# A change to a kernel

A Trainium2 kernel in raw Bass for eight cores. Each change is traced through the code before it is run; then its result is given, and at the end why.

## The inputs

From the reference program:

~~~python
D_MODEL = 1024
BATCH = 8
SEQ = 2048
DEPTH = 1
DEC_BATCH = 128
DEC_SEQ = 1
PAST_LEN = 16384
PAGE_SIZE = 128
D_A = D_MODEL
G_A = 8
D_B = D_MODEL
G_B = 8
DG_B = D_B // G_B
CHUNK = 128
CONV_W = 3
D_FF = 2816
P_DIM = 256
N_IN = 3 * D_A + 2 * D_B + 2 * D_MODEL
EPS = 1e-6
kernel_name = "hybrid_shortconv_gmlp_convffn_step"
def setup_inputs(seed: int = 0) -> dict:
    key = jax.random.key(seed)
    ks = jax.random.split(key, 24)
    f32 = jnp.float32
    def nrm(k, shape, scale):
        return jax.random.normal(k, shape, f32) * scale
    def gain(k, shape):
        return 1.0 + 0.05 * jax.random.normal(k, shape, f32)
    return {
        "x_prompt": nrm(ks[0], (BATCH, SEQ, D_MODEL), 1.0),
        "x_sample": nrm(ks[1], (DEC_BATCH, DEC_SEQ, D_MODEL), 1.0),
        "p_prompt": nrm(ks[2], (DEPTH, BATCH, SEQ, P_DIM), 1.0),
        "p_sample": nrm(ks[3], (DEPTH, DEC_BATCH, DEC_SEQ, P_DIM), 1.0),
        "state_conv_a": nrm(ks[4], (DEPTH, DEC_BATCH, CONV_W - 1, D_A), 1.0),
        "state_conv_ffn": nrm(ks[5], (DEPTH, DEC_BATCH, CONV_W - 1, 2 * D_FF), 1.0),
        "g_mix": gain(ks[6], (DEPTH, D_MODEL)),
        "w_in": nrm(ks[7], (DEPTH, D_MODEL, N_IN), D_MODEL ** -0.5),
        "w_conv_a": nrm(ks[8], (DEPTH, CONV_W, D_A), CONV_W ** -0.5),
        "w_out_a": nrm(ks[9], (DEPTH, D_A, D_MODEL), D_A ** -0.5),
        "g_v": gain(ks[10], (DEPTH, D_B)),
        "w_spatial": nrm(ks[11], (DEPTH, G_B, CHUNK, CHUNK), CHUNK ** -0.5),
        "b_spatial": 1.0 + 0.05 * jax.random.normal(ks[12], (DEPTH, G_B, CHUNK), f32),
        "w_out_b": nrm(ks[13], (DEPTH, D_B, D_MODEL), D_B ** -0.5),
        "w_o": nrm(ks[14], (DEPTH, D_MODEL, D_MODEL), 0.5 * D_MODEL ** -0.5),
        "g_ffn": gain(ks[15], (DEPTH, D_MODEL)),
        "w_up": nrm(ks[16], (DEPTH, D_MODEL, 2 * D_FF), D_MODEL ** -0.5),
        "w_conv_ffn": nrm(ks[17], (DEPTH, CONV_W, 2 * D_FF), CONV_W ** -0.5),
        "w_down": nrm(ks[18], (DEPTH, D_FF, D_MODEL), 0.5 * D_FF ** -0.5),
        "g_ple": gain(ks[19], (DEPTH, D_MODEL)),
        "w_ple_gate": nrm(ks[20], (DEPTH, D_MODEL, D_MODEL), D_MODEL ** -0.5),
        "w_ple": nrm(ks[21], (DEPTH, P_DIM, D_MODEL), P_DIM ** -0.5),
        "g_final": gain(ks[22], (D_MODEL,)),
    }
~~~

## The kernel

This version passes the check below. Parts that the changes do not touch are left out, as marked.

~~~python
import contextlib
import itertools
import numpy as np
import concourse.bass as bass
import concourse.mybir as mybir
from concourse.bass_utils import run_bass_kernel_spmd
F32 = mybir.dt.float32
BF16 = mybir.dt.bfloat16
AF = mybir.ActivationFunctionType
ALU = mybir.AluOpType
D = 1024
SEQ = 2048
NS = 16
# ... lines 14 to 16 left out
EPS = 1e-6
NCORES = 8
TT = 1040
# ... lines 20 to 44 left out
ITEMS = slab_items()
ITEM_W = {"w256": 256, "w512": 512, "ple": 1024}
ITEM_OFF = list(itertools.accumulate([128 * nk * ITEM_W[kind] for kind, _, _, nk, _ in ITEMS], initial=0))
NWPK = ITEM_OFF[-1]
class Sig:
    def __init__(self, book, name, step):
        self.sem, self.book, self.name, self.step, self.n = book.es.enter_context(book.nc.semaphore(name)), book, name, step, 0
    def up(self, *key):
        self.n += self.step
        self.book.counted[(self.name,) + key] = self.n
        return self.step
    def at(self, *key):
        return self.book.count((self.name,) + key)
# ... lines 58 to 60 left out
    def sig(self, name):
        return Sig(self, name, 1)
    def dma(self, name):
        return Sig(self, name, 16)
# ... lines 65 to 68 left out
        self.n, self.i, self.held, self.now, self.of, self.before = n, 0, set(), {}, {}, {}
    def fixed(self, name, s, n=1):
        self.of[name] = s
        self.before[name] = [self.now.get(b) for b in range(s, s + n)]
        for b in range(s, s + n):
            self.now[b] = name
    def half(self, name, s, k):
        self.of[name] = s
        self.before.setdefault(name, [None, None])[k] = self.now.get(s + k)
        self.now[s + k] = name
    def turn(self, name, n=1, hold=False):
        s = self.i % self.n
        while s + n > self.n or any(b in self.held for b in range(s, s + n)):
            s = (s + 1) % self.n
        self.i = (s + n) % self.n
        if hold:
            self.held.add(s)
        self.fixed(name, s, n)
    def let(self, name):
        self.held.discard(self.of[name])
# ... lines 89 to 95 left out
def up_order(p, cp):
# ... lines 97 to 103 left out
        return [(0, "a", 0), (0, "a", 1), (0, "b", 0), (0, "b", 1), "E0", "S0", (1, "a", 0), (1, "a", 1), (1, "b", 0), (1, "b", 1), "E1", "S1"]
# ... lines 105 to 112 stand in the diff
        for j in range(8):
# ... lines 114 to 136 left out
        if p == 1:
# ... lines 138 to 144 stand in the diff
            s.turn(("tg", p, t))
            if p == 1 and t == 3:
# ... lines 147 to 165 stand in the diff
        for t in range(8):
            s.turn(("n1", p, t), hold=True)
# ... lines 168 to 182 left out
            s.turn(("ss", 2))
# ... lines 184 to 200 stand in the diff
            s.turn(("yl", 0))
            s.turn(("yl", 1))
# ... lines 203 to 226 stand in the diff
            for what in "xcb":
# ... lines 228 to 260 left out
        for half in range(2):
# ... lines 262 to 270 left out
        for t in range(8):
            s.fixed(("g", p, t), 2 * (q % 3), 2)
            s.fixed(("e", p, t), 2 * ((q + 1) % 3), 2)
# ... lines 274 to 281 stand in the diff
                s.fixed(("n", 3), 7)
        if p == 0:
            v(1, 0, 8)
# ... lines 285 to 292 stand in the diff
def plan_ring():
    place, now, ptr = [], {}, 0
    for i, (kind, _, _, _, _) in enumerate(ITEMS + ITEMS):
# ... lines 296 to 308 left out
WIDES, ROWS, BANKS, PLACE, STAT = plan_wides(), plan_rows(), plan_banks(), plan_ring(), plan_stats()
class Items:
    def __init__(self):
# ... lines 312 to 317 left out
        self.up = [[next(n) for _ in range(2)] for _ in range(11)]
        self.dn = [[next(n) for _ in range(3)] for _ in range(2)]
        self.g = [next(n) for _ in range(2)]
# ... lines 321 to 329 stand in the diff
def build(known):
    nc = bass.Bass("TRN2", target_bir_lowering=False)
    def din(name, shape):
# ... lines 333 to 339 stand in the diff
    g_v = din("g_v", [D]); g_ffn = din("g_ffn", [D]); g_ple = din("g_ple", [D]); g_final = din("g_final", [D])
    wpk_d = din("wpk", [NWPK])
# ... lines 342 to 347 left out
    with es:
        def sb(name, shape, dt):
            return es.enter_context(nc.sbuf_tensor("s_" + name, list(shape), dt))
        h = sb("h", [128, 8, D], F32)
        hs = sb("hs", [128, 8, NS], F32)
        xn = sb("xn", [128, 8, TT], BF16)
# ... lines 354 to 357 left out
        us = R1[:, 9216 + 8 * TT:9216 + 16 * TT].rearrange("p (k t) -> p k t", k=8)
# ... lines 359 to 361 left out
        xst = [R1f[:, top - D:top]] + [R1f[:, 4608 + (t - 1) * D:4608 + t * D] for t in range(1, 8)]
# ... lines 363 to 366 left out
        idb = sb("idb", [128, 128], BF16)
        ones = sb("ones", [128, 128], BF16)
# ... lines 369 to 378 left out
        sfT = sb("sfT", [128, NS, 2, 44], F32)
        sacca = sb("sacca", [128, 8, NS], F32)
# ... lines 381 to 386 stand in the diff
        xnbs = [sb(f"xnb{i}", [128, 1024], BF16) for i in range(6)]
# ... lines 388 to 391 left out
        sig, dma = book.sig, book.dma
# ... lines 393 to 411 stand in the diff
        st_ca, st_cas, st_cf, st_cfs, st_ys = dma("st_ca"), dma("st_cas"), dma("st_cf"), dma("st_cfs"), dma("st_ys")
        st_yl = [dma("st_yl0"), dma("st_yl1")]
        def gcols(gi):
            return cols1[:, gi * 8:gi * 8 + 8]
# ... lines 416 to 419 left out
        def wide(*name):
            return wides[WIDES.of[name]]
        def row(*name):
            return xnbs[ROWS.of[name]]
        def bank(name, k=0):
            s = BANKS.of[name] + k
            return PS[:, s * 512:(s + 1) * 512]
# ... lines 427 to 429 left out
        def ss(name, rows=128):
            return st_ss[0:rows, STAT[name]:STAT[name] + 1]
        def rr(name, rows=128):
            return st_r[0:rows, STAT[name]:STAT[name] + 1]
        def item(p, i):
            kind, _, _, nk, _ = ITEMS[i]
            s, n, _ = PLACE[p * NIT + i]
            flat = ring[:, s:s + n, :].rearrange("p a b -> p (a b)")[:, 0:nk * ITEM_W[kind]]
            return flat.rearrange("p (k n) -> p k n", k=nk), flat
        def landed(p, i):
            s = l_w[PLACE[p * NIT + i][0]]
            return s.sem, s.at(p, i)
        def item_done(p, i):
# ... lines 443 to 460 left out
                    return (pe_ds, (half, q)) if p and q < 2 else (pe_dn, (p, half, 7, q))
# ... lines 462 to 469 stand in the diff
                return [(d_ab, a + (len(blocks_of(a[0])) - 1,))]
# ... lines 471 to 491 left out
        def row_done(name):
            kind, a = name[0], name[1:]
            if kind in ("v", "y", "yl"):
# ... lines 495 to 504 stand in the diff
        def bank_done(name):
# ... lines 506 to 513 stand in the diff
            if kind == "u":
# ... lines 515 to 542 left out
        def freed(plan, done, name, k=None):
            former = plan.before[name] if k is None else plan.before[name][k:k + 1]
            out = {}
            for use in former:
                for s, key in done(use) if use is not None else []:
                    out[s.name] = (s.sem, max(s.at(*key), out.get(s.name, (None, 0))[1]))
            return list(out.values())
        def pe_program(e):
            def group(out, pairs, start=True, stop=True):
                n = len(pairs)
                for k, (lhsT, rhs) in enumerate(pairs):
                    ins = e.matmul(out, lhsT=lhsT, rhs=rhs, start=start and k == 0, stop=stop and k == n - 1)
                return ins
            def turn_tile(name, src):
                pzb = bank(name).bitcast(BF16)
                for sem, n in freed(BANKS, bank_done, name):
                    e.wait_ge(sem, n)
                for k in range(8):
                    ins = e.transpose(out=pzb[:, k * 128:(k + 1) * 128], in_=src[:, k * 128:(k + 1) * 128], identity=idb[:, :])
                ins.then_inc(pe_tp.sem, pe_tp.up(*name))
            def value(p, half, t):
                wv, _ = item(p, IT.v[half])
                rows = NS if t == 8 else 128
# ... lines 566 to 572 stand in the diff
                e.wait_ge(a_ss.sem, a_ss.at(which))
                for sem, n in freed(BANKS, bank_done, ("n", which)):
# ... lines 575 to 592 stand in the diff
                blocks = blocks_of(p)
                nb = len(blocks)
                for jp in range(4):
                    for u in range(2):
                        j = 2 * jp + u
                        for w, what in enumerate("xcb"):
                            wv, _ = item(p, IT.mix[jp][w])
# ... lines 600 to 605 stand in the diff
                for jp in range(4):
                    wu, _ = item(p, IT.u[jp])
                    e.wait_ge(*landed(p, IT.u[jp]))
# ... lines 609 to 676 left out
                            turn_tile(("tp1", p, t), row("n1", p, t))
# ... lines 678 to 685 left out
                            for sem, v in freed(BANKS, bank_done, ("us", c)):
# ... lines 687 to 702 left out
                                        e.wait_ge(d_ev.sem, d_ev.at("tp1", p, t))
                            for sem, v in freed(BANKS, bank_done, ("up", p, c, ab_), q):
# ... lines 705 to 746 left out
                for t in range(8):
# ... lines 748 to 750 left out
                    for op, half in ((0, 0), (1, 0), (0, 1), (1, 1)) if last else ((0, 0), (0, 1), (1, 0), (1, 1)):
# ... lines 752 to 757 left out
                        else:
                            if t == 0 and half == 0:
                                e.wait_ge(*landed(p, IT.ple))
                                e.wait_ge(l_p.sem, l_p.at(p))
                            for sem, v in freed(BANKS, bank_done, ("e", p, t), half):
# ... lines 763 to 771 stand in the diff
                        for sem, v in freed(BANKS, bank_done, ("is",)):
                            e.wait_ge(sem, v)
                        pz = bank(("is",))
# ... lines 775 to 777 left out
                        ins.then_inc(pe_is.sem, pe_is.up())
                    if p == 1 and t == 4:
                        sample_sums(3)
                if p == 0:
# ... lines 782 to 796 stand in the diff
        def act_program(e):
            def square(src, junk, name, rows=128):
                e.activation(out=junk, in_=src, func=AF.Square, scale=1.0 / 32.0, accum_out=ss(name, rows)).then_inc(a_sq.sem, a_sq.up(*name))
            def norm_square(name, src):
                for sem, v in freed(ROWS, row_done, name):
                    e.wait_ge(sem, v)
                square(src, row(*name)[:, :], name)
            def sample_square(which):
                for sem, v in freed(ROWS, row_done, ("ss", which)):
                    e.wait_ge(sem, v)
                sq3 = row("ss", which)[:, 0:8 * NS].rearrange("p (k s) -> p k s", k=8)
# ... lines 808 to 816 stand in the diff
                    e.wait_ge(a_v.sem, a_v.at(p, 1, t))
                    square(vn3[0:rows, t, :], row("v", p, t)[0:rows, :], ("v", p, t), rows)
# ... lines 819 to 827 stand in the diff
            for p in range(2):
# ... lines 829 to 877 left out
                            e.copy(out=dst, in_=bank(("us", c))[:, 0:2 * NS].rearrange("p (a s) -> p a s", a=2)).then_inc(a_us.sem, a_us.up(c))
# ... lines 879 to 896 left out
                for half in range(2):
                    for grp in range(2):
                        for q in range(3):
                            if q == 2 and half == 1:
                                for t in range(grp * 4, grp * 4 + 4):
                                    e.wait_ge(d_hd.sem, d_hd.at(p, 1, t))
                                    norm_square(("n2", p, t), h[:, t, :])
# ... lines 904 to 909 stand in the diff
                def out_square(t):
                    for sem, v in freed(ROWS, row_done, ("y", p, t)):
# ... lines 912 to 914 left out
# ... lines 915 to 926 stand in the diff
# ... lines 927 to 941 left out
                    e.wait_ge(pe_g.sem, pe_g.at(p, t, 1))
# ... lines 943 to 952 stand in the diff
                        e.wait_ge(pe_is.sem, pe_is.at())
                        e.activation(out=wide("st")[:, 0:128], in_=bank(("is",))[:, 0:128], func=AF.Tanh, scale=0.5).then_inc(a_ist.sem, a_ist.up())
# ... lines 955 to 966 stand in the diff
                        value(1, 1, t)
        def dve_program(e):
            def turned(name, gi, tile):
                e.wait_ge(pe_tp.sem, pe_tp.at(*name))
                e.tensor_tensor(out=xn[:, :, tile * 128:(tile + 1) * 128], in0=bank(name).bitcast(BF16).rearrange("p (k t) -> p k t", k=8),
                                in1=bc_last(gcols(gi), 128), op=ALU.mult).then_inc(d_ev.sem, d_ev.up(*name))
            def norm_row(name, src, gains=None):
                e.wait_ge(g_r.sem, g_r.at(*name))
                out = row(*name)[:, :]
                if gains is None:
                    e.tensor_scalar_mul(out=out, in0=src, scalar1=rr(name)).then_inc(d_row.sem, d_row.up(*name))
                else:
                    e.scalar_tensor_tensor(out=out, in0=src, scalar=rr(name), in1=gbc[:, :], op0=ALU.mult, op1=ALU.mult).then_inc(
                        d_row.sem, d_row.up(*name))
# ... lines 981 to 996 left out
            def sample_norm(which, gi, out=None):
# ... lines 998 to 1001 left out
                e.tensor_tensor(out=t3, in0=hs[:, :, :], in1=bc_mid(rsS[:, 1, :], 8), op=ALU.mult).then_inc(d_fin.sem, d_fin.up(which, 0))
                e.wait_ge(d_fin.sem, d_fin.at(which, 0))
                e.tensor_tensor(out=t3 if out is None else out, in0=t3, in1=bc_last(gcols(gi), NS), op=ALU.mult).then_inc(
# ... lines 1005 to 1022 stand in the diff
                for j in range(8):
                    tx, cx = wide("tx", p, j), wide("cx", p, j)
                    for sem, v in freed(WIDES, wide_done, ("cx", p, j)):
# ... lines 1026 to 1089 left out
                for i in range(8):
                    for bi, (c0, n) in enumerate(blocks):
                        ta = wide("ta", p, i, bi)
                        for w, (gate, what) in enumerate((("ga", "ya"), ("gb", "yb"))):
                            th = ta[:, w * 512:w * 512 + n]
                            e.wait_ge(a_tanh.sem, a_tanh.at(p, i, bi, gate))
                            e.wait_ge(pe_gate.sem, pe_gate.at(p, i, bi, what))
                            e.scalar_tensor_tensor(out=th, in0=th, scalar=1.0, in1=bank(("gate", p, i, bi, what))[:, 0:n],
# ... lines 1098 to 1105 stand in the diff
                        e.wait_ge(l_gain.sem, l_gain.at("ffn", p))
# ... lines 1107 to 1187 left out
                def out_scale(t):
                    tg = wide("tg", p, t)
                    e.wait_ge(g_r.sem, g_r.at("y", p, t))
                    if p == 0 and t == 0:
# ... lines 1192 to 1197 stand in the diff
                        for half in range(2):
                            hc = slice(half * 512, (half + 1) * 512)
                            e.wait_ge(a_it.sem, a_it.at(p, t, half))
# ... lines 1201 to 1224 left out
                    elif p == 1 and t == 6:
# ... lines 1226 to 1233 stand in the diff
                        tg = wide("st")[:, 0:128]
                        e.wait_ge(a_ist.sem, a_ist.at())
                        e.scalar_tensor_tensor(out=tg, in0=tg, scalar=1.0, in1=bank(("is",))[:, 128:256], op0=ALU.add, op1=ALU.mult).then_inc(
# ... lines 1237 to 1241 left out
                    if p == 1 and t == 5:
# ... lines 1243 to 1252 stand in the diff
            gone = set()
            def load_items():
# ... lines 1255 to 1270 left out
            def power(name, eps, rows=128):
                e.wait_ge(a_sq.sem, a_sq.at(*name))
                e.tensor_tensor(out=ss(name, rows), in0=ss(name, rows), in1=epsc[0:rows, eps:eps + 1], op=ALU.add).then_inc(g_eps.sem, g_eps.up(*name))
                e.wait_ge(g_eps.sem, g_eps.at(*name))
                e.tensor_tensor(out=rr(name, rows), in0=ss(name, rows), in1=mhalf[0:rows, 0:1], op=ALU.pow).then_inc(g_r.sem, g_r.up(*name))
            def sample_power(which):
                e.wait_ge(d_rs.sem, d_rs.at(which))
                e.tensor_tensor(out=rsS[:, 1, :], in0=rsS[:, 0, :], in1=mhalf[:, :], op=ALU.pow).then_inc(g_rs.sem, g_rs.up(which))
# ... lines 1279 to 1293 stand in the diff
                power(("v", 0, t), 0)
            release(0, *IT.v)
            for p in range(2):
# ... lines 1297 to 1353 left out
                for half in range(2):
                    for grp in range(2):
                        for q in range(3):
# ... lines 1357 to 1359 left out
                            if p == 0 and half == 0 and (grp, q) == (1, 0):
# ... lines 1361 to 1366 stand in the diff
                        release(p, *IT.g, IT.ple)
# ... lines 1368 to 1383 left out
                    if p == 0 or t < 4:
                        e.wait_ge(d_im.sem, d_im.at(p, t, 1))
                        e.tensor_tensor(out=tg[:, 0:D], in0=tg[:, 0:D], in1=h[:, t, :], op=ALU.add).then_inc(g_ia.sem, g_ia.up(p, t))
                    if p == 0 and t > 0:
                        power(("y", p, t - 1), 1)
# ... lines 1389 to 1400 stand in the diff
                    load_items()
# ... lines 1402 to 1404 left out
        def sp_program(e):
# ... lines 1406 to 1414 stand in the diff
                e.wait_ge(d_row.sem, d_row.at(*name))
                e.dma_start_transpose(out=xn[:, :, tile * 128:(tile + 1) * 128], in_=row(*name)[:, :]).then_inc(l_tr[tile].sem, l_tr[tile].up(*name))
# ... lines 1417 to 1438 stand in the diff
            for sem, v in freed(WIDES, wide_done, ("tri",)):
                e.wait_ge(sem, v)
            e.dma_start(out=wide("tri")[:, 0:128], in_=tri_d[:, :]).then_inc(l_tri.sem, l_tri.up())
            e.dma_start(out=bbcw[:, :], in_=b_spatial.rearrange("j t -> (j t)").partition_broadcast(128)).then_inc(l_bb.sem, l_bb.up())
            e.dma_start(out=saT[:].rearrange("p s r j -> p (s r j)"), in_=sa_d[:, :]).then_inc(l_sa.sem, l_sa.up())
# ... lines 1444 to 1449 stand in the diff
                    put(("ob", 8), cvs_d[:, :], wide("ob", 8)[0:NS, 0:D])
# ... lines 1451 to 1462 left out
                if p == 1:
                    e.wait_ge(a_carry.sem, a_carry.at(p, 43))
# ... lines 1465 to 1479 stand in the diff
                if p == 0:
# ... lines 1481 to 1509 left out
    _, known = build(None)
    nc, _ = build(known)
# ... lines 1512 to 1518 left out
def make_in_maps(x_prompt, x_sample, p_prompt, p_sample, state_conv_a, state_conv_ffn,
# ... lines 1520 to 1535 left out
    for c in range(NCORES):
# ... lines 1537 to 1542 stand in the diff
        d["sa"] = f(by(state_conv_a[0, sl])); d["sf"] = f(by(state_conv_ffn[0, sl]))
# ... lines 1544 to 1566 left out
~~~

## The check

Each version is built for the chip and then run in the instruction-level simulator with its race detector on. The run must end, and the outputs must be finite and agree with the reference within bounds. A version can fail by a data race, a semaphore race, a deadlock, NaN or inf, wrong values, a read of memory that it has not written, or a refusal by the build. The simulator fills memory that was never written with NaN and refuses most reads of bytes that still belong to an earlier tile.

## Change 1, to the kernel above

~~~diff
--- before.py
+++ after.py
@@ -105,8 +105,6 @@
     return [(0, "a", 0), (0, "a", 1), (0, "b", 0), (0, "b", 1), "E0", (1, "a", 0), (1, "a", 1), (1, "b", 0), (1, "b", 1), "E1"]
 def plan_wides():
     s = Slots(8)
-    for t in range(8):
-        s.turn(("hj", t))
     s.turn(("ws",), hold=True)
     s.turn(("tri",), hold=True)
     for p in range(2):
@@ -138,7 +136,10 @@
             s.turn(("sc", 0))
             s.turn(("sc", 1))
         else:
+            for t in range(8):
+                s.turn(("xr", t))
             s.turn(("sn", 0))
+            s.turn(("rb",), hold=True)
         for t in range(8):
             if p == 1 and t == 1:
                 s.turn(("sn", 2))
@@ -147,19 +148,13 @@
                 s.turn(("st",))
             if p == 1 and t == 4:
                 s.turn(("sn", 3))
+        if p == 0:
+            s.let(("rb",))
     return s
 def plan_rows():
     s = Slots(6)
-    s.turn(("n0", 0), hold=True)
-    s.turn(("n0", 1), hold=True)
-    s.let(("n0", 0))
-    s.let(("n0", 1))
-    s.turn(("n0", 2), hold=True)
-    for t in range(8):
-        if t + 3 < 8:
-            s.turn(("n0", t + 3), hold=True)
-        if t + 2 < 8:
-            s.let(("n0", t + 2))
+    for k in range(8):
+        s.turn(("q0", k))
     for t in range(8):
         s.turn(("v", 0, t))
     for p in range(2):
@@ -184,17 +179,10 @@
         for t in range(8):
             if t > 0:
                 s.turn(("y", p, t - 1))
-            if p == 0 and t > 0:
-                s.turn(("nx", t - 1), hold=True)
-            if p == 0 and t > 2:
-                s.let(("nx", t - 3))
             if p == 1 and t == 3:
                 s.turn(("ss", 3))
         if p == 0:
-            s.turn(("nx", 7), hold=True)
             s.turn(("y", 0, 7))
-            for t in (5, 6, 7):
-                s.let(("nx", t))
             for t in v_tiles(1, 1):
                 s.turn(("v", 1, t))
         else:
@@ -203,24 +191,20 @@
     return s
 def plan_banks():
     s = Slots(8)
-    n_tp = 0
     n_v = 0
-    def tp(name):
-        nonlocal n_tp
-        n_tp += 1
-        s.fixed(name, 6 + n_tp % 2)
     def v(p, half, t):
         nonlocal n_v
         s.fixed(("v", p, half, t), n_v % 6)
         n_v += 1
-    tp(("tp0", 0))
-    tp(("tp0", 1))
-    for t in range(8):
-        v(0, 0, t)
-        if t + 2 < 8:
-            tp(("tp0", t + 2))
-    for t in range(8):
-        v(0, 1, t)
+    for t in range(6):
+        s.fixed(("v", 0, 0, t), t)
+    s.fixed(("st",), 6)
+    s.fixed(("v", 0, 0, 6), 7)
+    s.fixed(("v", 0, 0, 7), 0)
+    s.fixed(("bc", 0), 6)
+    s.fixed(("bc", 1), 1)
+    for t, b in enumerate((2, 3, 4, 5, 7, 0, 2, 3)):
+        s.fixed(("v", 0, 1, t), b)
     for p in range(2):
         nb = len(blocks_of(p))
         for j in range(8):
@@ -274,8 +258,6 @@
             q += 2
             if p == 1 and t == 1:
                 s.fixed(("n", 2), 7)
-            if p == 0 and t > 2:
-                tp(("tpx", t - 3))
             if p == 1 and t == 3:
                 s.fixed(("is",), 7)
             if p == 1 and t == 4:
@@ -285,8 +267,6 @@
             v(1, 0, 0)
             for t in range(1, 8):
                 v(1, 0, t)
-                if t in (1, 3, 4):
-                    tp(("tpx", {1: 5, 3: 6, 4: 7}[t]))
             for t in v_tiles(1, 1):
                 v(1, 1, t)
     return s
@@ -321,9 +301,13 @@
         self.ple = next(n)
 IT = Items()
 NIT = len(ITEMS)
+NEXT_STATS = {(0, 1, 0): (0, 1), (0, 1, 1): (2, 3), (0, 1, 2): (4, 5), (1, 0, 0): (6, 7)}
 def bc_mid(ap, reps):
     p = [list(x) for x in ap.ap]
     return bass.AP(ap.tensor, ap.offset, [p[0], [0, reps], p[1]])
+def bc_col(ap):
+    p = [list(x) for x in ap.ap]
+    return bass.AP(ap.tensor, ap.offset, [p[0], [0, 128]])
 def bc_last(ap, reps):
     p = [list(x) for x in ap.ap]
     return bass.AP(ap.tensor, ap.offset, [p[0], p[1], [0, reps]])
@@ -333,7 +317,8 @@
         return nc.dram_tensor(name, list(shape), F32, kind="ExternalInput").ap()
     def dout(name, shape):
         return nc.dram_tensor(name, list(shape), F32, kind="ExternalOutput").ap()
-    x_d = din("x", [SEQ, D])
+    x_d = din("x", [SEQ, D]); xt_d = din("xt", [2, 128, 8, 1024])
+    scr_d = nc.dram_tensor("scr", [1024], F32, kind="Internal").ap()
     xs_d = din("xs", [128, 8 * NS]); p_d = din("p", [128, 2, SEQ]); ps_d = din("ps", [128, 2, NS])
     sa_d = din("sa", [128, NS * 2 * 8]); sf_d = din("sf", [128, NS * 2 * 44])
     cst_d = din("cst", [128, NCST]); tri_d = din("tri", [128, 128])
@@ -381,6 +366,7 @@
         saccf = sb("saccf", [128, 44, NS], F32)
         st_ss = sb("st_ss", [128, 96], F32)
         st_r = sb("st_r", [128, 96], F32)
+        hilo = sb("hilo", [128, 2, 8], BF16)
         mhalf = sb("mhalf", [128, NS], F32)
         epsc = sb("epsc", [128, 2], F32)
         rsS = sb("rsS", [128, 2, NS], F32)
@@ -393,19 +379,24 @@
         pe_tp, pe_v, pe_mix, pe_u, pe_sp, pe_sd = sig("pe_tp"), sig("pe_v"), sig("pe_mix"), sig("pe_u"), sig("pe_sp"), sig("pe_sd")
         pe_gate, pe_o, pe_os, pe_n, pe_up, pe_us = sig("pe_gate"), sig("pe_o"), sig("pe_os"), sig("pe_n"), sig("pe_up"), sig("pe_us")
         pe_dn, pe_ds, pe_g, pe_e, pe_is = sig("pe_dn"), sig("pe_ds"), sig("pe_g"), sig("pe_e"), sig("pe_is")
+        pe_st, pe_bc = sig("pe_st"), sig("pe_bc")
         a_sq, a_v, a_x, a_tap0, a_u, a_tanh = sig("a_sq"), sig("a_v"), sig("a_x"), sig("a_tap0"), sig("a_u"), sig("a_tanh")
         a_tap2, a_carry, a_gelu, a_us, a_ss, a_gs = sig("a_tap2"), sig("a_carry"), sig("a_gelu"), sig("a_us"), sig("a_ss"), sig("a_gs")
-        a_it, a_ist, a_nx = sig("a_it"), sig("a_ist"), sig("a_nx")
+        a_it, a_ist, a_q = sig("a_it"), sig("a_ist"), sig("a_q")
         d_id, d_row, d_ev, d_cx, d_tap, d_taps, d_ab = sig("d_id"), sig("d_row"), sig("d_ev"), sig("d_cx"), sig("d_tap"), sig("d_taps"), sig("d_ab")
         d_vn, d_vo, d_ws, d_ts, d_us, d_uss, d_sacc = sig("d_vn"), sig("d_vo"), sig("d_ws"), sig("d_ts"), sig("d_us"), sig("d_uss"), sig("d_sacc")
         d_y, d_ho, d_hs, d_rs, d_fin, d_corr, d_conv = sig("d_y"), sig("d_ho"), sig("d_hs"), sig("d_rs"), sig("d_fin"), sig("d_corr"), sig("d_conv")
         d_sc, d_as, d_hd, d_im, d_ia, d_out, d_ist = sig("d_sc"), sig("d_as"), sig("d_hd"), sig("d_im"), sig("d_ia"), sig("d_out"), sig("d_ist")
+        d_xg, d_hl, d_xn = sig("d_xg"), sig("d_hl"), sig("d_xn")
         g_set, g_eps, g_r, g_cm, g_ca, g_sa, g_m = sig("g_set"), sig("g_eps"), sig("g_r"), sig("g_cm"), sig("g_ca"), sig("g_sa"), sig("g_m")
         g_act, g_ia, g_rs, g_s0 = sig("g_act"), sig("g_ia"), sig("g_rs"), sig("g_s0")
         l_cst, l_gain, l_ws, l_tri, l_bb = dma("l_cst"), dma("l_gain"), dma("l_ws"), dma("l_tri"), dma("l_bb")
         l_sa, l_sf, l_xs, l_gf, l_p, l_ps = dma("l_sa"), dma("l_sf"), dma("l_xs"), dma("l_gf"), dma("l_p"), dma("l_ps")
         l_h = [dma(f"l_h{t}") for t in range(8)]
         l_xst = [dma(f"l_xst{t}") for t in range(8)]
+        l_xr = [dma(f"l_xr{t}") for t in range(8)]
+        l_v = [dma(f"l_v{i}") for i in range(6)]
+        l_scr, l_rb = dma("l_scr"), dma("l_rb")
         l_tr = [dma(f"l_tr{t}") for t in range(8)]
         l_w = [dma(f"l_w{s}") for s in range(8)]
         st_w = [dma(f"st_w{b}") for b in range(8)]
@@ -462,8 +453,10 @@
             return pe_e, (p, 7, 1)
         def wide_done(name):
             kind, a = name[0], name[1:]
-            if kind == "hj":
-                return [(a_sq, ("n0",) + a)]
+            if kind == "xr":
+                return [(a_sq, ("nx",) + a)]
+            if kind == "rb":
+                return [(d_xn, (1, 1))]
             if kind in ("ws", "tri"):
                 return [(d_ws, ())]
             if kind == "tx":
@@ -495,10 +488,8 @@
                 return [(a_sq, name)]
             if kind == "ss":
                 return [(pe_n, a)]
-            if kind == "n0":
-                return [(pe_tp, ("tp0",) + a)]
-            if kind == "nx":
-                return [(pe_tp, ("tpx",) + a)]
+            if kind == "q0":
+                return [(pe_st, a)]
             if kind == "n1" and a[1] >= 6:
                 return [(pe_tp, ("tp1",) + a)]
             return [(l_tr[a[1]], name)]
@@ -506,8 +497,12 @@
             kind, a = name[0], name[1:]
             if kind == "v":
                 return [(a_v, a)]
-            if kind in ("tp0", "tp1", "tpx"):
+            if kind == "tp1":
                 return [(d_ev, name)]
+            if kind == "st":
+                return [(d_rs, ("x",))]
+            if kind == "bc":
+                return [(d_xn, (0,) + a)]
             if kind == "mix":
                 p, j, what, bi = a
                 return [{"x": (a_x, (p, j, bi)), "c": (d_cx, (p, j, bi)), "b": (d_ab, (p, j, bi))}[what]]
@@ -566,7 +561,12 @@
                 for sem, n in freed(BANKS, bank_done, ("v", p, half, t)):
                     e.wait_ge(sem, n)
                 pz = bank(("v", p, half, t))
-                group(pz[0:rows, :], [(xn[:, k, t * 128:t * 128 + rows], wv[:, k, :]) for k in range(8)]).then_inc(pe_v.sem, pe_v.up(p, half, t))
+                src = xn if p else us
+                for k in range(8):
+                    if p == 0 and half == 1 and t == 0 and k % 4 == 0:
+                        e.wait_ge(l_v[4 + k // 4].sem, l_v[4 + k // 4].at())
+                    ins = e.matmul(pz[0:rows, :], lhsT=src[:, k, t * 128:t * 128 + rows], rhs=wv[:, k, :], start=k == 0, stop=k == 7)
+                ins.then_inc(pe_v.sem, pe_v.up(p, half, t))
             def proj(out, wv, u, src, c0, n):
                 return group(out[:, 0:n], [(wv[:, k, u * 128:(u + 1) * 128], src[:, k, c0:c0 + n]) for k in range(8)])
             def sample_sums(which):
@@ -575,18 +575,32 @@
                     e.wait_ge(sem, n)
                 sq3 = row("ss", which)[:, 0:8 * NS].rearrange("p (k s) -> p k s", k=8)
                 group(bank(("n", which))[:, 0:NS], [(ones[:], sq3[:, k, :]) for k in range(8)]).then_inc(pe_n.sem, pe_n.up(which))
+            wv, _ = item(0, IT.v[0])
+            for k in range(8):
+                if k % 2 == 0:
+                    e.wait_ge(l_v[k // 2].sem, l_v[k // 2].at())
+                e.wait_ge(d_xg.sem, d_xg.at(k))
+                for t in range(6):
+                    ins = e.matmul(bank(("v", 0, 0, t)), lhsT=us[:, k, t * 128:(t + 1) * 128], rhs=wv[:, k, :], start=k == 0, stop=k == 7)
+                    if k == 7:
+                        ins.then_inc(pe_v.sem, pe_v.up(0, 0, t))
+                e.wait_ge(a_q.sem, a_q.at(k))
+                for t in range(8):
+                    ins = e.matmul(bank(("st",))[:, t:t + 1], lhsT=row("q0", k)[:, t * 128:(t + 1) * 128], rhs=ones[:, 0:1],
+                                   start=k == 0 and t == 0, stop=k == 7 and t == 7)
+                ins.then_inc(pe_st.sem, pe_st.up(k))
+            value(0, 0, 6)
+            value(0, 0, 7)
             e.wait_ge(d_id.sem, d_id.at())
-            for t in range(2):
-                e.wait_ge(d_row.sem, d_row.at("n0", t))
-                turn_tile(("tp0", t), row("n0", t))
-            e.wait_ge(*landed(0, IT.v[0]))
-            for t in range(8):
-                e.wait_ge(d_ev.sem, d_ev.at("tp0", t))
-                value(0, 0, t)
-                if t + 2 < 8:
-                    e.wait_ge(d_row.sem, d_row.at("n0", t + 2))
-                    turn_tile(("tp0", t + 2), row("n0", t + 2))
-            e.wait_ge(*landed(0, IT.v[1]))
+            e.wait_ge(d_hl.sem, d_hl.at(1))
+            for hf in range(2):
+                for sem, n in freed(BANKS, bank_done, ("bc", hf)):
+                    e.wait_ge(sem, n)
+                for t in range(4 * hf, 4 * hf + 4):
+                    for w in range(2):
+                        ins = e.matmul(bank(("bc", hf))[:, (t % 4) * 128:(t % 4 + 1) * 128], lhsT=bc_col(hilo[:, w, t:t + 1]), rhs=idb[:, :],
+                                       start=w == 0, stop=w == 1)
+                ins.then_inc(pe_bc.sem, pe_bc.up(hf))
             for t in range(8):
                 value(0, 1, t)
             for p in range(2):
@@ -600,6 +614,8 @@
                             if u == 0:
                                 e.wait_ge(*landed(p, IT.mix[jp][w]))
                             for bi, (c0, n) in enumerate(blocks):
+                                if p == 0 and j == 0 and what == "x":
+                                    e.wait_ge(d_xn.sem, d_xn.at(0, bi))
                                 for sem, v in freed(BANKS, bank_done, ("mix", p, j, what, bi)):
                                     e.wait_ge(sem, v)
                                 proj(bank(("mix", p, j, what, bi)), wv, u, xn, c0, n).then_inc(pe_mix.sem, pe_mix.up(p, j, what, bi))
@@ -763,9 +779,6 @@
                                 e.wait_ge(sem, v)
                             group(bank(("e", p, t), half), [(pT[:, k, tr], wpl[:, k, half * 512:(half + 1) * 512]) for k in range(2)]).then_inc(
                                 pe_e.sem, pe_e.up(p, t, half))
-                    if p == 0 and t > 2:
-                        e.wait_ge(a_nx.sem, a_nx.at(t - 3))
-                        turn_tile(("tpx", t - 3), row("nx", t - 3))
                     if p == 1 and t == 3:
                         e.wait_ge(d_fin.sem, d_fin.at(2, 1))
                         e.wait_ge(l_ps.sem, l_ps.at())
@@ -782,15 +795,10 @@
                     e.wait_ge(*landed(1, IT.v[0]))
                     e.wait_ge(d_fin.sem, d_fin.at(0, 1))
                     value(1, 0, 8)
-                    e.wait_ge(d_ev.sem, d_ev.at("tpx", 0))
-                    value(1, 0, 0)
-                    for t in range(1, 8):
-                        e.wait_ge(d_ev.sem, d_ev.at("tpx", t))
+                    for t in range(8):
+                        if t % 4 == 0:
+                            e.wait_ge(d_xn.sem, d_xn.at(1, t // 4))
                         value(1, 0, t)
-                        if t in (1, 3, 4):
-                            t2 = {1: 5, 3: 6, 4: 7}[t]
-                            e.wait_ge(a_nx.sem, a_nx.at(t2))
-                            turn_tile(("tpx", t2), row("nx", t2))
                     e.wait_ge(*landed(1, IT.v[1]))
                     for t in v_tiles(1, 1):
                         value(1, 1, t)
@@ -808,9 +816,11 @@
                 e.activation(out=sq3, in_=hs[:, :, :], func=AF.Square).then_inc(a_ss.sem, a_ss.up(which))
             def value(p, half, t):
                 rows = NS if t == 8 else 128
+                if p == 0 and half == 0:
+                    e.wait_ge(g_r.sem, g_r.at("n0", min(t // 2, 1)))
                 e.wait_ge(pe_v.sem, pe_v.at(p, half, t))
                 e.activation(out=vn3[0:rows, t, half * 512:(half + 1) * 512], in_=bank(("v", p, half, t))[0:rows, :],
-                             func=AF.Gelu_apprx_tanh).then_inc(a_v.sem, a_v.up(p, half, t))
+                             func=AF.Gelu_apprx_tanh, scale=1.0 if p else rr(("n0", t))).then_inc(a_v.sem, a_v.up(p, half, t))
                 if half == 1:
                     for sem, v in freed(ROWS, row_done, ("v", p, t)):
                         e.wait_ge(sem, v)
@@ -819,9 +829,11 @@
             e.dma_start(out=cst[:, :], in_=cst_d[:, :]).then_inc(l_cst.sem, l_cst.up())
             e.wait_ge(g_set.sem, g_set.at("mhalf"))
             e.activation(out=st_r[:, 95:96], in_=mhalf[:, 0:1], func=AF.Gelu_apprx_tanh)
-            for t in range(8):
-                e.wait_ge(l_h[t].sem, l_h[t].at(0))
-                square(h[:, t, :], wide("hj", t)[:, 0:512].bitcast(BF16), ("n0", t))
+            for k in range(8):
+                e.wait_ge(l_xst[k].sem, l_xst[k].at(0))
+                for sem, v in freed(ROWS, row_done, ("q0", k)):
+                    e.wait_ge(sem, v)
+                e.activation(out=row("q0", k)[:, :], in_=h[:, k, :], func=AF.Square).then_inc(a_q.sem, a_q.up(k))
             for half in range(2):
                 for t in range(8):
                     value(0, half, t)
@@ -904,6 +916,10 @@
                             if p == 0 and half == 0 and (grp, q) == (0, 2):
                                 e.wait_ge(l_xs.sem, l_xs.at())
                                 sample_square(0)
+                            if p == 0:
+                                for t in NEXT_STATS.get((half, grp, q), ()):
+                                    e.wait_ge(l_xr[t].sem, l_xr[t].at())
+                                    square(wide("xr", t)[:, 0:D], wide("xr", t)[:, 0:D], ("nx", t))
                 if p == 1:
                     e.wait_ge(d_hs.sem, d_hs.at(1))
                     sample_square(2)
@@ -915,12 +931,6 @@
                     else:
                         e.wait_ge(g_ia.sem, g_ia.at(p, t))
                     square(wide("tg", p, t)[:, 0:D], row("y", p, t)[:, :], ("y", p, t))
-                def next_square(t):
-                    e.wait_ge(l_xst[t].sem, l_xst[t].at())
-                    norm_square(("nx", t), xst[t])
-                def next_scale(t):
-                    e.wait_ge(g_r.sem, g_r.at("nx", t))
-                    e.activation(out=row("nx", t)[:, :], in_=xst[t], func=AF.Identity, scale=rr(("nx", t))).then_inc(a_nx.sem, a_nx.up(t))
                 for t in range(8):
                     tg = wide("tg", p, t)
                     for sem, v in freed(WIDES, wide_done, ("tg", p, t)):
@@ -943,10 +953,6 @@
                     e.activation(out=tg[:, 0:D], in_=bank2(("g", p, t)), func=AF.Tanh, scale=0.5).then_inc(a_it.sem, a_it.up(p, t, 1))
                     if t > 0:
                         out_square(t - 1)
-                    if p == 0 and t > 0:
-                        next_square(t - 1)
-                    if p == 0 and t > 1:
-                        next_scale(t - 2)
                     if p == 1 and t == 3:
                         for sem, v in freed(WIDES, wide_done, ("st",)):
                             e.wait_ge(sem, v)
@@ -955,12 +961,9 @@
                         e.wait_ge(d_ist.sem, d_ist.at(1))
                         sample_square(3)
                 if p == 0:
-                    next_square(7)
-                    next_scale(6)
                     value(1, 0, 8)
                     value(1, 0, 0)
                     out_square(7)
-                    next_scale(7)
                     for t in range(1, 8):
                         value(1, 0, t)
                     for t in v_tiles(1, 1):
@@ -1005,18 +1008,22 @@
                     d_fin.sem, d_fin.up(which, 1))
             e.wait_ge(l_cst.sem, l_cst.at())
             e.tensor_copy(out=idb[:], in_=idf).then_inc(d_id.sem, d_id.up())
-            norm_row(("n0", 0), h[:, 0, :])
-            norm_row(("n0", 1), h[:, 1, :])
-            turned(("tp0", 0), 0, 0)
-            turned(("tp0", 1), 0, 1)
-            norm_row(("n0", 2), h[:, 2, :])
-            for t in range(8):
-                if t + 3 < 8:
-                    for sem, v in freed(ROWS, row_done, ("n0", t + 3)):
-                        e.wait_ge(sem, v)
-                    norm_row(("n0", t + 3), h[:, t + 3, :])
-                if t + 2 < 8:
-                    turned(("tp0", t + 2), 0, t + 2)
+            for k in range(8):
+                e.wait_ge(l_xst[k].sem, l_xst[k].at(0))
+                e.tensor_scalar_mul(out=us[:, k, 0:1024], in0=h[:, k, :], scalar1=gcols(0)[:, k:k + 1]).then_inc(d_xg.sem, d_xg.up(k))
+            n0 = STAT[("n0", 0)]
+            e.wait_ge(pe_st.sem, pe_st.at(7))
+            e.tensor_scalar_add(out=st_ss[:, n0:n0 + 8], in0=bank(("st",))[:, 0:8], scalar1=EPS).then_inc(d_rs.sem, d_rs.up("x"))
+            e.wait_ge(g_r.sem, g_r.at("n0", 1))
+            e.tensor_copy(out=hilo[:, 0, :], in_=st_r[:, n0:n0 + 8]).then_inc(d_hl.sem, d_hl.up(0))
+            e.wait_ge(d_hl.sem, d_hl.at(0))
+            e.tensor_tensor(out=hilo[:, 1, :], in0=st_r[:, n0:n0 + 8], in1=hilo[:, 0, :], op=ALU.subtract).then_inc(d_hl.sem, d_hl.up(1))
+            for hf in range(2):
+                e.wait_ge(pe_bc.sem, pe_bc.at(hf))
+                for k in range(8):
+                    ins = e.scalar_tensor_tensor(out=xn[:, k, hf * 512:(hf + 1) * 512], in0=h[:, k, hf * 512:(hf + 1) * 512], scalar=gcols(0)[:, k:k + 1],
+                                                 in1=bank(("bc", hf)), op0=ALU.mult, op1=ALU.mult)
+                ins.then_inc(d_xn.sem, d_xn.up(0, hf))
             for p in range(2):
                 blocks = blocks_of(p)
                 nb = len(blocks)
@@ -1098,8 +1105,7 @@
                                                    op0=ALU.add, op1=ALU.mult).then_inc(d_y.sem, d_y.up(p, i, bi, what))
                 for t in range(8):
                     e.wait_ge(pe_o.sem, pe_o.at(p, t))
-                    if p == 1:
-                        e.wait_ge(l_h[t].sem, l_h[t].at(1))
+                    e.wait_ge(l_h[t].sem, l_h[t].at(p))
                     e.scalar_tensor_tensor(out=h[:, t, :], in0=h[:, t, :], scalar=2.0, in1=bank2(("o", p, t)), op0=ALU.mult, op1=ALU.add).then_inc(
                         d_ho.sem, d_ho.up(p, t))
                     if t == 1:
@@ -1192,6 +1198,16 @@
                         e.wait_ge(l_gf.sem, l_gf.at())
                     e.scalar_tensor_tensor(out=tg[:, 0:D], in0=tg[:, 0:D], scalar=rr(("y", p, t)), in1=gfbc[:, :], op0=ALU.mult, op1=ALU.mult).then_inc(
                         d_out.sem, d_out.up(p, t))
+                def next_norm(hf, ks):
+                    c = slice(hf * 512, (hf + 1) * 512)
+                    e.wait_ge(pe_g.sem, pe_g.at(0, 4 * hf + 3, 1))
+                    e.wait_ge(l_rb.sem, l_rb.at())
+                    for k in ks:
+                        e.wait_ge(l_xst[k].sem, l_xst[k].at(1))
+                        ins = e.scalar_tensor_tensor(out=xn[:, k, c], in0=xst[k][:, c], scalar=gcols(0)[:, k:k + 1], in1=wide("rb")[:, c],
+                                                     op0=ALU.mult, op1=ALU.mult)
+                        if k == 7:
+                            ins.then_inc(d_xn.sem, d_xn.up(1, hf))
                 for t in range(8):
                     tg = wide("tg", p, t)
                     if p == 1 and t == 7:
@@ -1226,8 +1242,8 @@
                         out_scale(5)
                     elif t >= 2:
                         out_scale(t - 2)
-                    if p == 0 and t > 2:
-                        turned(("tpx", t - 3), 0, t - 3)
+                    if p == 0 and t >= 4:
+                        next_norm(0, (2 * t - 8, 2 * t - 7))
                     if p == 1 and t == 1:
                         sample_norm(2, 2, xn[:, :, 1024:1040])
                     if p == 1 and t == 3:
@@ -1243,10 +1259,8 @@
                         sample_norm(3, 3)
                 if p == 0:
                     out_scale(6)
-                    turned(("tpx", 5), 0, 5)
-                    turned(("tpx", 6), 0, 6)
+                    next_norm(1, range(8))
                     out_scale(7)
-                    turned(("tpx", 7), 0, 7)
         def pool_program(e):
             issued = [0]
             limit = [1]
@@ -1279,15 +1293,25 @@
             e.memset(mhalf[:], -0.5).then_inc(g_set.sem, g_set.up("mhalf"))
             e.memset(epsc[:, 0:1], EPS)
             e.memset(epsc[:, 1:2], 4.0 * EPS)
-            load_items()
-            e.memset(ones[:], 1.0 / 1024.0)
+            def load_value(half, parts):
+                i = IT.v[half]
+                _, flat = item(0, i)
+                src = wpk_d[ITEM_OFF[i]:ITEM_OFF[i] + 128 * 4096].rearrange("(p l) -> p l", p=128)
+                n = 4096 // len(parts)
+                for q, s in enumerate(parts):
+                    e.dma_start(out=flat[:, q * n:(q + 1) * n], in_=src[:, q * n:(q + 1) * n]).then_inc(s.sem, s.up())
+            load_value(0, l_v[0:4])
+            e.memset(ones[:], 1.0 / 1024.0).then_inc(g_set.sem, g_set.up("ones"))
             e.memset(carry_a[:], 0.0).then_inc(g_set.sem, g_set.up("all"))
             e.wait_ge(g_set.sem, g_set.at("all"))
-            for t in range(8):
-                power(("n0", t), 0)
-                if t == 5:
-                    limit[0] = 2
-                    load_items()
+            e.wait_ge(l_xst[5].sem, l_xst[5].at(0))
+            load_value(1, l_v[4:6])
+            issued[0] = 2
+            n0 = STAT[("n0", 0)]
+            e.wait_ge(d_rs.sem, d_rs.at("x"))
+            for q, (lo, hi) in enumerate(((0, 2), (2, 8))):
+                e.tensor_tensor(out=st_r[:, n0 + lo:n0 + hi], in0=st_ss[:, n0 + lo:n0 + hi], in1=mhalf[:, lo:hi], op=ALU.pow).then_inc(
+                    g_r.sem, g_r.up("n0", q))
             limit[0] = 2 * NIT
             load_items()
             for t in range(8):
@@ -1361,6 +1385,9 @@
                                 sample_power(0)
                             if grp == 1:
                                 release(p, IT.dn[half][q])
+                            if p == 0:
+                                for t in NEXT_STATS.get((half, grp, q), ()):
+                                    power(("nx", t), 0)
                 for t in range(8):
                     tg = wide("tg", p, t)
                     if t == 7:
@@ -1389,12 +1416,9 @@
                     if p == 0 and t == 1:
                         limit[0] = NIT + 2
                         load_items()
-                    if p == 0 and t > 0:
-                        power(("nx", t - 1), 0)
                     if p == 1 and t == 4:
                         sample_power(3)
                 if p == 0:
-                    power(("nx", 7), 0)
                     power(("y", 0, 7), 1)
                     limit[0] = 2 * NIT
                     e.wait_ge(pe_v.sem, pe_v.at(1, 0, 6))
@@ -1406,9 +1430,8 @@
             def load_h(p, t):
                 r0 = p * 1024 + t * 128
                 e.dma_start(out=h[:, t, :], in_=x_d[r0:r0 + 128, :]).then_inc(l_h[t].sem, l_h[t].up(p))
-            def load_xst(t):
-                r0 = 1024 + t * 128
-                e.dma_start(out=xst[t], in_=x_d[r0:r0 + 128, :]).then_inc(l_xst[t].sem, l_xst[t].up())
+            def load_xt(p, k):
+                e.dma_start(out=xst[k] if p else h[:, k, :], in_=xt_d[p, :, k, :]).then_inc(l_xst[k].sem, l_xst[k].up(p))
             def gain(src, *key):
                 e.dma_start(out=gbc[:], in_=src.partition_broadcast(128)).then_inc(l_gain.sem, l_gain.up(*key))
             def turn(name, tile):
@@ -1417,22 +1440,11 @@
             def put(name, dst, src):
                 s = st_w[WIDES.of[name]]
                 e.dma_start(out=dst, in_=src).then_inc(s.sem, s.up(*name))
-            load_h(0, 0)
-            load_h(0, 1)
-            e.wait_ge(l_h[0].sem, l_h[0].at(0))
-            load_h(0, 2)
-            e.wait_ge(*landed(0, IT.v[0]))
-            load_h(0, 3)
-            e.wait_ge(l_h[1].sem, l_h[1].at(0))
-            load_h(0, 4)
-            e.wait_ge(l_h[2].sem, l_h[2].at(0))
-            load_h(0, 5)
-            e.wait_ge(l_h[3].sem, l_h[3].at(0))
-            load_h(0, 6)
-            e.wait_ge(l_h[4].sem, l_h[4].at(0))
-            load_h(0, 7)
+            for k in range(8):
+                load_xt(0, k)
             e.wait_ge(a_v.sem, a_v.at(0, 0, 7))
             gain(g_v, "v", 0)
+            e.wait_ge(d_xn.sem, d_xn.at(0, 1))
             for sem, v in freed(WIDES, wide_done, ("ws",)):
                 e.wait_ge(sem, v)
             e.dma_start(out=wide("ws")[:, 0:1024], in_=w_spatial[:, :]).then_inc(l_ws.sem, l_ws.up())
@@ -1444,6 +1456,8 @@
             e.dma_start(out=sfT[:].rearrange("p s r c -> p (s r c)"), in_=sf_d[:, :]).then_inc(l_sf.sem, l_sf.up())
             e.dma_start(out=hs[:].rearrange("p k s -> p (k s)"), in_=xs_d[:, :]).then_inc(l_xs.sem, l_xs.up())
             e.dma_start(out=gfbc[:], in_=g_final.partition_broadcast(128)).then_inc(l_gf.sem, l_gf.up())
+            for t in range(8):
+                load_h(0, t)
             for p in range(2):
                 if p == 1:
                     e.wait_ge(d_vo.sem, d_vo.at(8))
@@ -1465,15 +1479,27 @@
                     e.dma_start(out=cf_d[:, :], in_=carry_f[:].rearrange("p r c -> p (r c)")).then_inc(st_cf.sem, st_cf.up())
                     e.wait_ge(a_us.sem, a_us.at(21))
                     e.dma_start(out=cfs_d[:, :], in_=sfT[:].rearrange("p s r c -> p (s r c)")).then_inc(st_cfs.sem, st_cfs.up())
+                if p == 0:
+                    for t in range(8):
+                        for sem, v in freed(WIDES, wide_done, ("xr", t)):
+                            e.wait_ge(sem, v)
+                        e.dma_start(out=wide("xr", t)[:, 0:D], in_=x_d[1024 + t * 128:1024 + (t + 1) * 128, :]).then_inc(l_xr[t].sem, l_xr[t].up())
+                    nx = STAT[("nx", 0)]
+                    e.wait_ge(g_r.sem, g_r.at("nx", 7))
+                    e.dma_start(out=scr_d[:].rearrange("(t p) -> p t", p=128), in_=st_r[:, nx:nx + 8], allow_slow_non_contiguous=True).then_inc(l_scr.sem, l_scr.up())
+                    for sem, v in freed(WIDES, wide_done, ("rb",)):
+                        e.wait_ge(sem, v)
+                    e.wait_ge(l_scr.sem, l_scr.at())
+                    e.dma_start(out=wide("rb")[:, 0:1024], in_=scr_d.partition_broadcast(128)).then_inc(l_rb.sem, l_rb.up())
                 for t in range(8):
                     if t == 6 and p == 0:
                         e.wait_ge(pe_dn.sem, pe_dn.at(0, 1, 7, 2))
-                        load_xst(0)
-                        load_xst(1)
+                        load_xt(1, 0)
+                        load_xt(1, 1)
                     turn(("n2", p, t), t)
                 if p == 0:
-                    for t in range(2, 8):
-                        load_xst(t)
+                    for k in range(2, 8):
+                        load_xt(1, k)
                 def put_y(t):
                     e.wait_ge(d_out.sem, d_out.at(p, t))
                     put(("tg", p, t), y_d[p * 1024 + t * 128:p * 1024 + (t + 1) * 128, :], wide("tg", p, t)[:, 0:D])
@@ -1537,6 +1563,7 @@
         sl = slice(c * NS, (c + 1) * NS)
         d = dict(shared)
         d["x"] = f(x_prompt[c])
+        d["xt"] = f(np.asarray(x_prompt[c]).reshape(2, 1024, 8, 128).transpose(0, 3, 2, 1))
         d["xs"] = f(np.asarray(x_sample[sl, 0]).reshape(NS, 8, 128).transpose(2, 1, 0).reshape(128, 8 * NS))
         d["p"] = f(np.asarray(p_prompt[0, c]).reshape(SEQ, 2, 128).transpose(2, 1, 0))
         d["ps"] = f(np.asarray(p_sample[0, sl, 0]).reshape(NS, 2, 128).transpose(2, 1, 0))
~~~

### Trace

1. The diff, in order.
 - plan_wides: `hj` goes; eight `xr` and a held `rb` come in for p=0.
 - plan_rows: `n0` and `nx` go; `q0` ×8 over 6 slots.
 - plan_banks: `tp0`/`tpx` go; v(0,0,0..5) take banks 0-5, `st` 6, v6 bank 7, v7 bank 0, `bc` banks 6 and 1, v(0,1,t) banks 2,3,4,5,7,0,2,3.
 - Helpers and storage: NEXT_STATS, bc_col, DRAM `xt` and `scr`, tile `hilo`, new semaphores.
 - PE: value reads `us` for p=0; statistics matmuls against `ones`; broadcast matmuls; d_xn waits.
 - ACT: squares of h into `q0`, Gelu with scale rr, squares of `xr`.
 - DVE: scaled us, hilo, xn, next_norm, l_h wait for both p.
 - Pool: value weights in six DMAs, `ones` with a signal, pow in two parts, power of nx.
 - SP: transposed loads, a later load of h, `xr`, `scr`, `rb`.
 - Host: `xt`.

2. Bank order at the start. v(0,0,7) on bank 0 waits a_v(0,0,0). ACT waits `g_r.at("n0", 0)`, Pool waits `d_rs.at("x")`, and DVE waits `pe_st.at(7)`. PE raises that before value(0,0,7), so no cycle forms. bc 0 on bank 6 waits d_rs("x"), the reader of `st`; bc 1 on bank 1 waits a_v(0,0,1). v(0,1,0) on bank 2 follows a_v(0,0,2). These waits chain forward only.

3. Rows: q0 6 reuses slot 0 and waits pe_st(0). PE raises it after a_q(0) and d_xg(0), and neither needs q0 6. q0 7 follows pe_st(1) likewise. No stall here.

4. Does the statistics group lose partial sums? Eight columns of bank 6 share one group. `start=k == 0 and t == 0` clears the bank's bits once; t=1..7 at k=0 find clear bits and overwrite, and k=1..7 add. The Trainium skill's PSUM page states that first_mm clears bits over the whole bank and that a matmul without it overwrites where the bit is clear. Interleaved v groups sit in banks 0-5, apart from 6. Sums are right given `ones` = 1/1024.

5. Broadcast: lhsT is hilo's column repeated 128 times with step 0, and rhs is the identity, so each output row holds the rstd of tokens n. hi + lo is accumulated at once (w=0 start, w=1 add) before the next t clears the bank's bits; the data of earlier columns stays. `d_id` and `d_hl.at(1)` are waited for.

6. Every operand of the first PE loop, k=0: `us[:, 0]` is closed by `d_xg.at(0)`; `wv[:, 0, :]` by `l_v[0]`, whose quarter holds k=0,1 (1024 of 4096 elements); `row("q0", 0)` by `a_q.at(0)`. The remaining operand is `ones[:, 0:1]`, written on Pool by `e.memset(ones[:], 1.0 / 1024.0).then_inc(g_set.sem, g_set.up("ones"))`. Which wait orders this read after the memset?
 - g_set counts: mhalf 1, ones 2, all 3 (the epsc memsets raise nothing).
 - PE in the printed start, from `def pe_program` through the helpers to this loop, waits only on l_v, d_xg, a_q; no g_set.
 - a_q(0) comes from ACT, whose only g_set wait is `g_set.at("mhalf")`, value 1, before `ones` is written. It then waits l_xst[0] (issued by SP) and row frees, which are empty for k=0.
 - d_xg(0) comes from DVE after l_cst (issued by ACT) and l_xst[0]; neither carries Pool's memset.
 - l_v[0..3] are DMAs that Pool issues before the memset, by `load_value(0, l_v[0:4])`. Their completion says nothing of a later Pool instruction.
 - Waits on later trips: k=2, 4, 6 add l_v[1..3], with the same answer. l_v[4], issued after `g_set.at("all")`, is waited for only in value(0,1,0), after all 64 statistics matmuls.
 So nothing orders the write of `ones` before its reads at k=0. The architecture page says that engines run in parallel and synchronize only through semaphores.

7. Why did the earlier order hold? The removed prologue did not read `ones` on PE; the printed users are sample_sums, much later, behind chains containing Pool's g_r after `g_set.at("all")`. The change moves the first reader to the front without a wait. The signal name "ones" is raised, and no printed line waits for it. The left-out Pool lines are the load_items body, the release helper and later loops, which cannot order PE's first loop.

8. Timing: the memset follows four DMA issues on Pool, whereas the reader needs a 512 KiB load plus a square. The value is therefore probably present when read, and the failure would be an unordered pair rather than NaN. If the memset were late, unwritten bytes would be read instead.

9. Remaining places. The second half loads after `l_xst[5]`, with no former tile in the ring. `load_h(0,t)` comes after `d_xn.at(0, 1)`, by which time DVE has read h; ACT's reads precede through a_q → pe_st → d_rs → g_r → d_hl → pe_bc. DVE's residual now waits `l_h[t].at(p)`.

10. `scr` is written, then read after `l_scr`; `rb` is read after `l_rb`, and wide_done holds it to d_xn(1,1). next_norm(0) overwrites xn columns 0-511 after pe_g(0,3,1), and next_norm(1) columns 512-1023 after pe_g(0,7,1). xst[k] is waited for by `l_xst[k].at(1)`. The xst slices from index 1 start at R1f 4608. The layout of vn3 is left out, so its overlap is not judged.

11. Weighing: the unordered pair in step 6, Pool's write of `ones` against PE's read, exists on every schedule and at the very start. Nothing else traced fails. The forecast is that the race detector reports a data race on SBUF `ones`; a read of unwritten bytes is the less likely form.

Verdict before the run: it fails with a data race (chance of passing: 8 in 100).

### Result

The version failed with a data race.

~~~text
RaceCondition: Single-core race (core 0)
READ(s_ones) without proper synchronization with prior op WRITE(s_ones) which is Pool instruction #12, but this READ is only synchronized with Pool instructions through #5.
Prior Instruction I-10588 :  PL Memset out=[dt.bfloat16@s_ones_set:[[128, 128], [1, 128]]] mode=Const constant=14976  update:S[g_set]++1
Current Instruction I-55 :  PE Matmult out=[dt.float32@pq_set+3072:[[4096, 128], [1, 1]]] in=[dt.bfloat16@s_ones_set:[[128, 128], [1, 1]], dt.bfloat16@s_xnb0_set:[[1024, 128], [1, 128]]] start_tensor_calc=True stop_tensor_calc=False tile_size=(128, 128) tile_position=(0, 0) 
~~~

## Trying a fix

Step 6 found this fault: Pool #12, the Memset I-10588 of `s_ones`, against PE Matmult I-55, synchronized with Pool only through #5. PE needs `g_set.at("ones")` before its first statistics matmul. The printed later readers on PE follow that wait.

~~~diff
--- before.py
+++ after.py
@@ -576,4 +576,5 @@
                 sq3 = row("ss", which)[:, 0:8 * NS].rearrange("p (k s) -> p k s", k=8)
                 group(bank(("n", which))[:, 0:NS], [(ones[:], sq3[:, k, :]) for k in range(8)]).then_inc(pe_n.sem, pe_n.up(which))
+            e.wait_ge(g_set.sem, g_set.at("ones"))
             wv, _ = item(0, IT.v[0])
             for k in range(8):
~~~

The wait for `g_set` at 2 puts every PE read of `ones` after its memset, whose completion raises that count. Pool waits for nothing before it, so no cycle forms, and the third increment follows the counted two on Pool. The remaining risk is a second fault hidden behind this early stop, chiefly in the `R1` overlaps or the `xr` and `rb` slots, whose layout is partly left out. The traced chains there hold. Chance of passing: 80 in 100.

The patched version passed the check.

The run confirms that the wait on `g_set` at 2 cures the race and that no second fault shows behind it in the simulator; the patched version was not run on a chip. The wait stands ahead of the whole loop, so it also holds the six value matmuls of k=0, which do not read `ones`. It could stand beside `e.wait_ge(a_q.sem, a_q.at(k))`; that placing was not run.

## Why change 1 failed

The rule is on the Trainium skill's architecture page: engines run in parallel and only semaphores order them, so a read on one engine is ordered after a write on another only if a wait before the read, directly or through a chain of waits, needs a count that is raised once the write is done. Before the change the start of PE's program had no read of `ones`, and the printed later readers came behind Pool's `g_r`. A chip would be harmed if the memset came late; the loads ahead of the read make that unlikely.

The trace in hindsight. Step 6 decided it: it took the operands of the first trip one by one, and step 4's bank 6 holds as well. Step 9's "with no former tile in the ring" rests on `plan_ring`, which is left out, and step 10 leaves the xst overlap with vn3 open. The patched version keeps those lines, so its pass settles both for the simulator only. Step 8's remark that the value is probably present when read was not tested on a chip.

To carry over. When a change moves the first reader of a setup constant to the front of an engine's program, follow every wait before that read back to the engine that writes the constant, and check that one of them, directly or through a chain, needs the write's own count or one ordered after the write, rather than an earlier signal.
